# A change to a kernel

A Trainium2 kernel in raw Bass. Each change is traced through the code before it is run; then its result is given, and at the end why.

## The inputs

From the reference program:

~~~python
D_MODEL = 1024
BATCH = 1
SEQ = 512
DEPTH = 1
DEC_BATCH = 8
DEC_SEQ = 8
PAST_LEN = 2048
PAGE_SIZE = 128
A_GROUPS = ((128, 1), (512, 4), (2048, 16))
A_N_GROUPS = 3
A_HEADS = 8
A_HEAD_DIM = 64
A_WIDTH = A_HEADS * A_HEAD_DIM
A_STEPS = 128
A_BLOCK = 128
B_CHUNK = 128
B_GROUPS = 8
B_WIDTH = D_MODEL
B_GROUP_DIM = B_WIDTH // B_GROUPS
MOE_GROUPS = 4
MOE_EXPERTS_PER_GROUP = 4
MOE_EXPERTS = MOE_GROUPS * MOE_EXPERTS_PER_GROUP
MOE_TOP_K = 2
MOE_HIDDEN = 512
EPS = 1e-6
IN_COLS = 3 * A_N_GROUPS * A_WIDTH + 2 * B_WIDTH + 2 * D_MODEL
kernel_name = 'hybrid_dilated_attn_sgu_hmoe_step'
_drawn_inputs = setup_inputs
def setup_inputs(seed: int = 0) -> dict:
    key = jax.random.key(seed)
    ks = iter(jax.random.split(key, 40))
    def nrm(shape, scale):
        return jax.random.normal(next(ks), shape, jnp.float32) * scale
    L, D = DEPTH, D_MODEL
    x_prompt = nrm((BATCH, SEQ, D), 1.0)
    x_sample = nrm((DEC_BATCH, DEC_SEQ, D), 1.0)
    cache_kv_w128 = nrm((L, DEC_BATCH, min(A_GROUPS[0][0], PAST_LEN), 2, A_HEADS, A_HEAD_DIM), 1.0)
    cache_kv_w512 = nrm((L, DEC_BATCH, min(A_GROUPS[1][0], PAST_LEN), 2, A_HEADS, A_HEAD_DIM), 1.0)
    cache_kv_w2048 = nrm((L, DEC_BATCH, min(A_GROUPS[2][0], PAST_LEN), 2, A_HEADS, A_HEAD_DIM), 1.0)
    c_prompt = nrm((BATCH, D), 1.0)
    c_sample = nrm((DEC_BATCH, D), 1.0)
    return {
        'x_prompt': x_prompt,
        'x_sample': x_sample,
        'cache_kv_w128': cache_kv_w128,
        'cache_kv_w512': cache_kv_w512,
        'cache_kv_w2048': cache_kv_w2048,
        'c_prompt': c_prompt,
        'c_sample': c_sample,
        'w_ada': nrm((L, D, 6 * D), 0.5 * D ** -0.5),
        'b_ada': nrm((L, 6 * D), 0.02),
        'norm1_g': 1.0 + nrm((L, D), 0.05),
        'norm2_g': 1.0 + nrm((L, D), 0.05),
        'w_in': nrm((L, D, IN_COLS), D ** -0.5),
        'sgu_ln_g': 1.0 + nrm((L, B_WIDTH), 0.05),
        'sgu_ln_b': nrm((L, B_WIDTH), 0.02),
        'sgu_w': jnp.tril(nrm((L, B_GROUPS, B_CHUNK, B_CHUNK), B_CHUNK ** -0.5)),
        'sgu_b': 1.0 + nrm((L, B_GROUPS, B_CHUNK), 0.1),
        'w_pa': nrm((L, A_WIDTH, D), A_WIDTH ** -0.5),
        'w_pb': nrm((L, B_WIDTH, D), B_WIDTH ** -0.5),
        'w_o': nrm((L, D, D), D ** -0.5),
        'w_route_group': nrm((L, D, MOE_GROUPS), D ** -0.5),
        'b_route_group': nrm((L, MOE_GROUPS), 0.01),
        'w_route_expert': nrm((L, MOE_GROUPS, D, MOE_EXPERTS_PER_GROUP), D ** -0.5),
        'b_route_expert': nrm((L, MOE_GROUPS, MOE_EXPERTS_PER_GROUP), 0.01),
        'w_gate': nrm((L, MOE_EXPERTS, D, MOE_HIDDEN), D ** -0.5),
        'w_up': nrm((L, MOE_EXPERTS, D, MOE_HIDDEN), D ** -0.5),
        'w_down': nrm((L, MOE_EXPERTS, MOE_HIDDEN, D), MOE_HIDDEN ** -0.5),
        'normf_g': 1.0 + nrm((D,), 0.05),
        'w_ada_final': nrm((D, 2 * D), 0.5 * D ** -0.5),
        'b_ada_final': nrm((2 * D,), 0.02),
    }
def setup_inputs(seed=0):
    import zlib
    import numpy as np
    out = dict(_drawn_inputs(seed))
    spreads = {}
    factors = {'cache_kv_w128': 5.943,
     'cache_kv_w512': 2.905,
     'norm2_g': 3.394,
     'sgu_ln_b': 2.753,
     'sgu_b': 4.274,
     'b_route_group': 8.0,
     'b_route_expert': 8.0,
     'cache_kv_w2048': 4.329}
    for name, (base, spread) in spreads.items():
        noise = np.random.default_rng([zlib.crc32(name.encode()), seed]).standard_normal(out[name].shape)
        drawn = base * np.exp(spread * noise) if base else spread * noise
        out[name] = __import__('jax').numpy.asarray(drawn.astype(out[name].dtype))
    for name, factor in factors.items():
        out[name] = (out[name] * factor).astype(out[name].dtype)
    return out
~~~

## The kernel

This version passes the check below. Parts that the changes do not touch are left out, as marked.

~~~python
from contextlib import ExitStack
import numpy as np
import concourse.bass as bass
from concourse import mybir
F32 = mybir.dt.float32
F32R = mybir.dt.float32r
U32 = mybir.dt.uint32
ALU = mybir.AluOpType
ACT = mybir.ActivationFunctionType
AX = mybir.AxisListType
P = 128
D = 1024
KD = D // P
SEQ, NB, NT = 512, 8, 8
NS = NB * NT
TILES = 5
ROWS = [P] * 4 + [NS]
TOK = SEQ + NS
# ... lines 19 to 23 left out
CH = 512
# ... lines 25 to 30 left out
SLOT = 4096
# ... lines 32 to 44 left out
    at = 0
# ... lines 46 to 115 left out
def copy_keys(tp, KT, kTs, wait_keys_read):
    def copy(eng, unit, b, x):
# ... lines 118 to 122 left out
        if tp.users[u] == "act":
            unit.activation(dst[:, :, STEPS:KEYS], new, ACT.Copy)
# ... lines 125 to 128 left out
        if tp.users[u] == "act":
            unit.activation(dst[:, :, 0:STEPS], src, ACT.Copy).then_inc(tp.done(u), 1)
# ... lines 131 to 137 left out
        self.users, self.first = [], {}
    def stage(self, name, uses, user):
        self.first[name] = len(self.users)
# ... lines 141 to 153 left out
def build(nc, t, out):
    ctx = ExitStack()
    with ctx:
# ... lines 157 to 163 left out
        WK0 = MIX0 + TILES * D
        KEPT0 = WK0 + WORK
# ... lines 166 to 182 left out
        def at(start, *shape):
            return shaped(arena[:, start:start + int(np.prod(shape))], shape)
        laid = {}
        def part(start, *shape):
            n = int(np.prod(shape))
            if (start, n) not in laid:
                laid[start, n] = nc.alloc_sbuf_tensor_at(f"part_{start}_{n}", [P, n], F32R, offset=base + 4 * start)
# ... lines 190 to 198 left out
        mix = at(MIX0, TILES, D)
# ... lines 200 to 203 left out
        mod = at(WK0, 3, 2, D)
        gain1 = at(WK0 + 4096, D)
        lng, lnb = at(WK0 + 5120, D), at(WK0 + 6144, D)
        x0 = at(WK0 + 7168, TILES, D)
        obT, obT_lo = parts(WK0, KEPT0, KD, TOK)
        sguw = at(WK0 + 12288, H, P)
        sguT = at(WK0 + 13312, H, P)
        sguTs = at(WK0 + 14336, H, NS)
        crow = at(MIX0, D)
        modrow = at(MIX0 + 1024, CH)
        modbias = at(MIX0 + 2048, CH)
        junk1 = at(MIX0 + 3072, D)
        qn = at(MIX0, TILES, CH)
        kn = at(MIX0 + 2560, TILES, CH)
        vn = at(MIX0 + 5120, 4, CH)
        qT = at(MIX0 + 7168, 4, SEQ)
        kT = at(MIX0 + 9216, 4, SEQ)
        scs = [at(MIX0, H, 2 * P), at(MIX0 + 11264, H, 2 * P)]
        pT = at(MIX0 + 13312, 2, H, P)
        abias = at(MIX0 + 15360, 2, H, P)
        oe = at(MIX0 + 17408, 2, OW)
        cT, row_a = at(KEPT0 + 4608, KD, 32), at(KEPT0 + 4864, CH)
        rowbias = at(MIX0 + 18976, 2, CH)
        KT = at(MIX0, KT_SLOTS, 4, KEYS)
        om = at(MIX0 + 5440, AW)
        pT01, pT2, pTn = at(MIX0 + 5952, 2, P), at(MIX0 + 6208, 2, P), at(MIX0 + 6464, P)
        ssc = at(MIX0 + 6592, 2, 3, KEYS)
        sbias = at(MIX0 + 7408, 3, KEYS)
        vnew = at(MIX0 + 7816, 2, AW)
        Qm = at(MIX0 + 8840, 2 * 2048 + 16)
        oin = at(MIX0 + 12960, 4, 3 * OW)
        pnew = at(MIX0 + 19296, 3 * NT)
        gain = at(WK0 + 6144, D)
        sga = at(WK0 + 7168, TILES, D)
        x1 = sga
        mixT, mixT_lo = hT, hT_lo
        gt_tmp = at(WK0 + 14336, CH)
        hrow = at(MIX0, TILES, D)
        junk = at(KEPT0 + 6 * CH, D)
        h2T = at(HT0, KD, TOK)
        wrt = stat[:, 340:500].rearrange("p (k n) -> p k n", k=KD)
        brt = stat[:, 312:332]
        snm, sden, sf = (stat[:, 512 + 6 * n:518 + 6 * n].rearrange("p (b g) -> p b g", b=2) for n in range(3))
        smin = stat[:, 530:532]
        gp, w1, w2 = (stat[:, 540 + 5 * n:545 + 5 * n] for n in range(3))
        rounds_f = stat[:, 560:561]
        rounds_u = stat[:, 561:562].bitcast(U32)
        tok_u = stat[:, 600:620].bitcast(U32).rearrange("p (k i a) -> p k i a", k=2, i=TILES)
        row_u = stat[:, 570:580].bitcast(U32).rearrange("p (k i) -> p k i", k=2)
        slot_u = stat[:, 580:584].bitcast(U32).rearrange("p (b n) -> p b n", b=2)
        dest_u = stat[:, 584:588].bitcast(U32).rearrange("p (b n) -> p b n", b=2)
        RT0 = KEPT0 + 6 * CH + D
        def rt(start, *shape):
            return at(RT0 + start, *shape)
        lg, eg = rt(0, TILES, 20), rt(100, TILES, 4)
        eq4, cand4, on_g, on_1, on_2 = (rt(120 + 20 * n, TILES, 4) for n in range(5))
        esel, esel2 = rt(220, TILES, 4), rt(240, TILES, 4)
        sc5, id5, e1m, e2m = (rt(260 + 5 * n, TILES) for n in range(4))
        pick, m1, m2, mask, place = (rt(280 + 80 * n, TILES, 16) for n in range(5))
        rowf = rt(680, 2, TILES)
        tmp5 = rt(690, TILES, 4, 4)
        MOE_SLOTS = 6
        TAIL0 = MOE_SLOTS * SLOT
        xg = at(TAIL0, 2, D)
# ... lines 268 to 273 stand in the diff
            return at(first, 4, CH), *parts(first + HALF, first, 4, CH)
        yg = at(4 * SLOT, TILES, 2, D)
        junk_end = at(4 * SLOT + TILES * 2 * D, D)
        sgubT, sgubTs = stat[:, 640:648], stat[:, 648:656]
        ss, rs, lnr = stat[:, 152:157], stat[:, 160:165], stat[:, 168:173]
        bns = stat[:, 176:236].rearrange("p (i n) -> p i n", i=TILES)
        mv = stat[:, 240:250].rearrange("p (i n) -> p i n", i=TILES)
        nmin = stat[:, 176:208].rearrange("p (i h) -> p i h", i=4)
        fw, fd = (stat[:, a:a + 96].rearrange("p (i g h) -> p i g h", i=4, g=3) for a in (312, 408))
        KV_OUTS = [4, 4 + 10, 4 + 10 + 10]
        const_in, x_in, c_in = sem("const_in"), sem("x_in"), sem("c_in")
        slot_in = [sem(f"slot_in{i}") for i in range(SLOTS)]
        mm_filled, mm_act, mm_dve = sem("mm_filled"), sem("mm_act"), sem("mm_dve")
        tp_filled, tp_act, tp_dve = sem("tp_filled"), sem("tp_act"), sem("tp_dve")
        act_step, dve_step, pool_step = sem("act_step"), sem("dve_step"), sem("pool_step")
        silu_done = sem("silu_done")
        hi_done, lo_done = sem("hi_done"), sem("lo_done")
        turned_hi = sem("turned_hi")
        row_out, mod_in = sem("row_out"), sem("mod_in")
        ada_read, ada_out = sem("ada_read"), sem("ada_out")
        rowbias_in = [sem(f"rowbias_in{n}") for n in range(2)]
        q_zero, gain_used = sem("q_zero"), sem("gain_used")
        bias_zero, mix_out, mix_back = sem("bias_zero"), sem("mix_out"), sem("mix_back")
        bias_in, rowbias_zero = sem("bias_in"), sem("rowbias_zero")
        o_out = [sem(f"o_out{i}") for i in range(2)]
        stat_set = sem("stat_set")
        gain_in, sq_done, var_done, sqrt_done, hn_done = (sem(n) for n in (
            "gain_in", "sq_done", "var_done", "sqrt_done", "hn_done"))
        sgu_in, ln_in, lnvar, lnsqrt, vn_done, vout = (sem(n) for n in (
            "sgu_in", "ln_in", "lnvar", "lnsqrt", "vn_done", "vout"))
        sb_in, pn_ready = sem("sb_in"), sem("pn_ready")
        vnew_in = [sem(f"vnew_in{i}") for i in range(2)]
        q_spread, kt_read, s_max, s_exp, p_ready = (sem(n) for n in (
            "q_spread", "kt_read", "s_max", "s_exp", "p_ready"))
        def pair(name):
            return [sem(f"{name}{n}") for n in range(2)]
        half_in = [sem(f"half_in{n}") for n in range(MOE_SLOTS)]
        idx_in, xg_in, dest_in, y_out = pair("idx_in"), pair("xg_in"), pair("dest_in"), pair("y_out")
        x_filled, x_hi, x_lo, gate_read, gate_filled, sg_done, up_read, up_filled, ac_done = (sem(n) for n in (
            "x_filled", "x_hi", "x_lo", "gate_read", "gate_filled", "sg_done", "up_read", "up_filled", "ac_done"))
        at_filled, at_hi, at_lo, y0_filled, y1_filled, y0_out, y1_out, e_hi, e_lo = (sem(n) for n in (
            "at_filled", "at_hi", "at_lo", "y0_filled", "y1_filled", "y0_out", "y1_out", "e_hi", "e_lo"))
        sq3, var3, sqrt3, y_done, y_final = (sem(n) for n in ("sq3", "var3", "sqrt3", "y_done", "y_final"))
        yg_in = pair("yg_in")
        x2_done = sem("x2_done")
        pool_turn = sem("pool_turn")
        x1_in, x1_done, h2_done, rt_in, rt_exp_in, rt_exp, mask_done, rows_done, zero_out, tok_out = (
            sem(n) for n in ("x1_in", "x1_done", "h2_done", "rt_in", "rt_exp_in", "rt_exp", "mask_done", "rows_done",
                             "zero_out", "tok_out"))
        hn_scaled, vn_scaled = sem("hn_scaled"), sem("vn_scaled")
        y1_scaled = sem("y1_scaled")
        sq2, var2, sqrt2 = sem("sq2"), sem("var2"), sem("sqrt2")
        h2_out, xg_zero = sem("h2_out"), sem("xg_zero")
        kv_out, abias_in, scored, exped, oin_in, lse_dif, lse_exp, oc_done = (
            sem(n) for n in ("kv_out", "abias_in", "scored", "exped",
                             "oin_in", "lse_dif", "lse_exp", "oc_done"))
        mm = Ring([psum[:, b, :] for b in range(5)], mm_filled, mm_act, mm_dve)
        ada_bank = psum[:, 5, :]
        tp = Ring([psum[:, b, :] for b in (6, 7)], tp_filled, tp_act, tp_dve)
        tp.stage("c", 1, "dve")
        for s in range(2):
            mm.stage(f"shift{s}", 2, "act")
            mm.stage(f"scale{s}", 2, "dve")
        tp.stage("h", 2 * TILES, "dve")
        mm.stage("v", 2 * TILES, "act")
        tp.stage("sgu", 3, "dve")
        tp.stage("rep", 1, "dve")
        mm.stage("u", 2 * TILES, "act")
        mm.stage("sgu", 2 * TILES, "dve")
        tp.stage("ob", 2 * TILES, "dve")
        mm.stage("gb", 2 * TILES, "act")
        mm.stage("pb", 2 * TILES, "dve")
        GT = [(g, i, [i - 1, i] if g == 0 and i else [i]) for g in range(3) for i in range(4)]
        for g in range(3):
            if g == 0:
                mm.stage("q0", TILES, "act")
            mm.stage(f"k{g}", TILES, "dve")
            mm.stage(f"w{g}", TILES, "act")
            tp.stage(f"qk{g}", 2 * TILES, "act")
            for i in range(5):
                if i < 4:
                    mm.stage(f"s{g}{i}", 2 * len(GT[4 * g + i][2]), "dve")
                if i == 4 and g < 2:
                    mm.stage(f"q{g + 1}", TILES, "act")
                if i:
                    tp.stage(f"p{g}{i - 1}", 2 * len(GT[4 * g + i - 1][2]), "act")
                    mm.stage(f"o{g}{i - 1}", 1, "dve")
        PT_AT = 11
        KT_USER = ["act", "dve"] * 6 + ["act"]
# ... lines 363 to 385 left out
        modp, mods = dram("modp", (2, 3 * D)), dram("mods", (2, NS, 3 * D))
        mixd = dram("mixd", (TOK, D))
        h2d = dram("h2d", (TOK, D))
        yd = dram("yd", (2 * TOK + CAP, D))
# ... lines 390 to 406 left out
        def put_chunks(name, last, w, js, between=None):
            for j, pair_ in zip(js, last):
                for m, h in zip(pair_, halves(w, j)):
                    put(name, [m], h)
                    split[-1] = True
                    if between is not None:
# ... lines 413 to 418 left out
        def put_ada(G, count):
            w, _, col = ada[G]
            for _ in range(count):
# ... lines 422 to 468 left out
                eng.sem_inc(s, count)
        block = ctx.enter_context(nc.Block())
        def wait_slot_read(eng, n):
            last = slot_last[n]
            if isinstance(last, tuple):
                eng.wait_ge(ada_read if last[0] == "ada" else tp_filled, last[1] + 1)
            else:
                eng.wait_ge(mm_filled, last + 1)
        def wait_keys_read(eng, n):
            b, x = divmod(n, XT)
            quad = [x < x1_ for _, x1_ in QUADS].index(True)
            if quad == 3:
                eng.wait_ge(mm_filled, mm.first[f"ss{b}"] + 1)
            else:
                eng.wait_ge(kt_read, 3 * b + quad + 1)
        def store_rows(eng, G):
            eng.wait_ge(ada_out, G + 1)
            for j in range(4):
                r, at_ = 4 * (G - 1) + j, 32 * j
                cols = slice((r % 6) * CH, (r % 6 + 1) * CH)
                eng.dma_start(modp[r // 6:r // 6 + 1, cols], row_a[at_:at_ + 1, :]).then_inc(row_out, 16)
                eng.dma_start(mods[r // 6].rearrange("(b t) n -> b t n", t=NT)[:, :, cols],
                              row_a[at_ + 1:at_ + 9, :].unsqueeze(1).to_broadcast([NB, NT, CH])).then_inc(row_out, 16)
        @block.sync
        def _(sp):
            for n, src in enumerate(stream):
                if n >= SLOTS:
                    wait_slot_read(sp, n - SLOTS)
                if split[n]:
                    sp.dma_start(half_slot(n)[0], src).then_inc(slot_in[n % SLOTS], 16)
                else:
                    for part_, a in src if isinstance(src, list) else [(slice(0, src.shape[1]), src)]:
                        dst = slot(n).rearrange("p (k n) -> p k n", n=a.shape[-1])[:, part_, :]
                        sp.dma_start(dst, a).then_inc(slot_in[n % SLOTS], 16)
                for G in range(1, 4):
                    if n == S0[f"ada{G}"][-1] + SLOTS + 1:
                        store_rows(sp, G)
            def load(w, e, at_, h):
                src = w[bass.ds(e, 1)] if at_ < 4 else w[bass.ds(e, 1), :, h * CH:(h + 1) * CH]
                src = src.rearrange("a (k p) n -> p (a k) n", p=P)
                src = src[:, 4 * h:4 * h + 4, :] if at_ < 4 else src
                sp.dma_start(expert_half(at_ + h)[0], src).then_inc(half_in[at_ + h], 16)
            for at_ in range(4):
                last = max(n for n in range(N_SLOTS) if n % SLOTS == at_)
                wait_slot_read(sp, last)
                load(t[("w_gate", "w_up")[at_ // 2]][0], 0, at_ - at_ % 2, at_ % 2)
            sp.wait_ge(mm_filled, mm.first["rt"] + TILES)
            for h in range(2):
                load(t["w_down"][0], 0, 4, h)
            def next_pair(w, at_, read, n, e):
# ... lines 519 to 527 stand in the diff
                    one = (it % PAIRS) * 2 + 1 if par == 0 else ((it + 1) % PAIRS) * 2
                    two = ((it + 1) % PAIRS) * 2 + par
                    next_pair(t["w_up"][0], 2, UP_READ, n + 2, one)
                    next_pair(t["w_gate"][0], 0, GATE_READ, n + 2, two)
                    next_pair(t["w_down"][0], 4, DOWN_READ, n + 2, one)
            next_pair(t["w_up"][0], 2, UP_READ, rounds * E_ALL, E_ALL - 1)
            next_pair(t["w_down"][0], 4, DOWN_READ, rounds * E_ALL, E_ALL - 1)
        @block.gpsimd
        def _(pool):
            pool.dma_start(crow[0:1, :], t["c_prompt"]).then_inc(c_in, 16)
            pool.dma_start(crow[1:1 + NB, :], t["c_sample"]).then_inc(c_in, 16)
            pool.dma_start(cst[:, :], t["consts"]).then_inc(const_in, 16)
            pool.dma_start(x0[:, 0:4, :], t["x_prompt"][0].rearrange("(i p) d -> p i d", p=P)).then_inc(x_in, 16)
            pool.dma_start(x0[0:NS, 4, :], t["x_sample"].rearrange("b t d -> (b t) d")).then_inc(x_in, 16)
            pool.dma_start(gain1, t["norm1_g"].partition_broadcast(P)).then_inc(gain_in, 16)
            def load_biases(dst, G, signal):
                _, b, col = ada[G]
                for j in range(4):
                    c0 = col * ADA_COLS + j * CH
                    pool.dma_start(dst[32 * j:32 * j + 9, :], b[c0:c0 + CH].rearrange("(a n) -> a n", a=1
                                                                                     ).partition_broadcast(9)
                                   ).then_inc(signal, 16)
            def row_biases(G):
                if G == 1:
                    pool.memset(rowbias, 0.0).then_inc(rowbias_zero, 1)
                    pool.wait_ge(rowbias_zero, 1)
                if G == 3:
                    pool.wait_ge(ada_out, 2)
                load_biases(rowbias[:, (G - 1) % 2, :], G, rowbias_in[(G - 1) % 2])
            def load_modulation(norm):
                pool.wait_ge(row_out, 32 * (8, 12)[norm])
                for v, which in enumerate((2, 0, 1)):
                    cols = slice(v * D, (v + 1) * D)
                    pool.dma_start(mod[:, which, 0, :], modp[norm:norm + 1, cols].partition_broadcast(P)).then_inc(mod_in, 16)
                    pool.dma_start(mod[0:NS, which, 1, :], mods[norm, :, cols]).then_inc(mod_in, 16)
            pool.memset(modbias, 0.0).then_inc(bias_zero, 1)
            pool.wait_ge(bias_zero, 1)
            load_biases(modbias, 0, bias_in)
            pool.dma_start(slots_d, t["empty_slots"]).then_inc(zero_out, 16)
            pool.dma_start(tok_u.rearrange("p k i a -> p (k i a)"), t["token_places"]).then_inc(zero_out, 16)
            pool.wait_ge(zero_out, 32)
            pool.dma_start(sguw, t["sgu_w"][0].rearrange("g t s -> t g s")).then_inc(sgu_in, 16)
            pool.dma_start(stat[0:H, 384:512], t["sgu_b"][0]).then_inc(sgu_in, 16)
            pool.dma_start(lng, t["sgu_ln_g"].partition_broadcast(P)).then_inc(ln_in, 16)
            pool.dma_start(lnb, t["sgu_ln_b"].partition_broadcast(P)).then_inc(ln_in, 16)
            def add_shift(i, x, shift, scaled, done):
                n = ROWS[i]
                pool.wait_ge(scaled, i + 1)
                nc.gpsimd.tensor_tensor(x[0:n, :], x[0:n, :], shift[0:n, :], ALU.add).then_inc(done, 1)
            mm.wait_emptied(pool, mm.first["shift1"] + 1)
# ... lines 578 to 639 left out
            for i in range(TILES):
                pool.wait_ge(h2_done, i + 1)
                pool.dma_start(h2d[i * P:i * P + ROWS[i], :], hrow[0:ROWS[i], i, :]).then_inc(h2_out, 16)
            pool.wait_ge(gain_used, 1)
            pool.dma_start(gain, t["normf_g"].rearrange("(a n) -> a n", a=1).partition_broadcast(P)).then_inc(gain_in, 16)
            pool.wait_ge(h2_out, 16 * TILES)
# ... lines 646 to 658 left out
            def fetch(it, par, turned):
# ... lines 660 to 662 left out
                if turned is not None:
# ... lines 664 to 667 left out
            def scatter(row, after, par):
                pool.dma_start(dest_u[:, par, :], slots_d[bass.ds(row, CAP), :]).then_inc(dest_in[par], 16)
                pool.wait_ge(dest_in[par], after * 16)
                pool.wait_ge(y0_out, after * 2 + par)
                pool.wait_ge(y1_out, after * 2 + par)
                pool.wait_ge(y_out[1 - par], after * 16 if par == 0 else after * 16 + 16)
# ... lines 674 to 708 left out
        def _(pe):
# ... lines 710 to 722 left out
            def three_passes(out_, hi, lo, w_hi, w_lo, start, stop):
                nc.tensor.matmul(out_, hi, w_hi, start=start, stop=False)
                nc.tensor.matmul(out_, hi, w_lo, start=False, stop=False)
                last_product[0] = nc.tensor.matmul(out_, lo, w_hi, start=False, stop=stop)
# ... lines 727 to 738 left out
            def project(name, lhs, j, g=0, ada_from=None):
                for half in range(2):
                    for i in range(TILES):
                        half_product(name, lhs, j, g, half, i)
                    if ada_from is not None:
                        ada_step(g + 1, ada_from + half)
            def half_product(name, lhs, j, g, half, i):
                n = S0[name][2 * j + half]
                half_wait(n)
                _, w_hi, w_lo = half_slot(n)
# ... lines 749 to 751 left out
                for k in range(4):
                    hi, lo = ((x[:, 4 * half + k, SEQ:TOK] if i == 4 else perm(x[:, 4 * half + k, :], g, i))
                              for x in lhs)
                    three_passes(mm.bank(m)[0:ROWS[i], :], hi, lo, w_hi[:, k, :], w_lo[:, k, :],
# ... lines 756 to 999 left out
                    ins = nc.tensor.matmul(tp.bank(m)[:, 16 * i:16 * i + 16], c_("before") if own_tile else c_("ones"),
                                           mask[:, e, :], start=(e == 0), stop=last)
# ... lines 1002 to 1017 left out
            def hidden(par, bank, at_, h, split_to, done):
                pe.wait_ge(e_lo, split_to)
                _, w_hi, w_lo = expert_half(at_ + h)
# ... lines 1021 to 1029 left out
            def down(done, split_to):
                pe.wait_ge(at_lo, done)
                for c in range(2):
                    pe.wait_ge(e_lo, split_to + c)
                    pe.wait_ge((y0_out, y1_out)[c], done)
                    _, w_hi, w_lo = expert_half(4 + c)
# ... lines 1036 to 1042 left out
            hidden(0, GATE, 0, 0, 7, gate_read)
            hidden(0, GATE, 0, 1, 8, gate_filled)
            def expert(n, par, after):
                for c in range(2):
                    turn_tokens(1 - par, n + 1, after, c)
                hidden(par, UP, 2, 0, n * 6 + 9, up_read)
                hidden(par, UP, 2, 1, n * 6 + 10, up_filled)
                pe.wait_ge(x_lo, n * 2 + 4)
                pe.wait_ge(sg_done, n + 1)
                hidden(1 - par, GATE, 0, 0, n * 6 + 11, gate_read)
                turn_hidden(n + 1)
                hidden(1 - par, GATE, 0, 1, n * 6 + 12, gate_filled)
                down(n + 1, n * 6 + 13)
            expert(0, 0, 0)
            with pe.Fori(0, rounds * PAIRS - 1) as it:
                expert(it * 2 + 1, 1, it + 1)
                expert(it * 2 + 2, 0, it + 1)
# ... lines 1060 to 1065 left out
        def _(act):
# ... lines 1067 to 1071 left out
            def empty(ring, m, dst, n, func, scale=1.0, cols=CH, src=None):
                ring.wait_filled(act, m)
                nc.scalar.activation(dst, ring.bank(m)[0:n, 0:cols] if src is None else src, func,
                                     scale=scale).then_inc(ring.done(m), 1)
            parted = [0]
            def split_to(last):
                for n in range(parted[0], min(last + 1, N_SLOTS)):
                    if split[n]:
                        raw, hi, _ = half_slot(n)
                        act.wait_ge(slot_in[n % SLOTS], slot_total[n])
                        nc.scalar.activation(hi, raw, ACT.Copy).then_inc(hi_done, 1)
                    parted[0] = n + 1
            def turn_hi(first, u, n, dst):
                tp.wait_filled(act, first + u)
                nc.scalar.activation(dst, tp.bank(first + u)[:, 0:4 * n].rearrange("p (k n) -> p k n", k=4),
                                     ACT.Copy).then_inc(turned_hi, 1)
            def turn_in(first, u, n, dst):
                m = first + u
                empty(tp, m, dst, P, ACT.Copy, src=tp.bank(m)[:, 0:4 * n].rearrange("p (k n) -> p k n", k=4))
# ... lines 1091 to 1103 left out
            for s in range(2):
                w = (P, NS)[s]
                for j in range(2):
                    m = mm.first[f"shift{s}"] + j
                    empty(mm, m, mod[0:w, 0, s, j * CH:(j + 1) * CH], w, ACT.Copy)
# ... lines 1109 to 1138 left out
            def copy_q(g):
                for i in range(TILES):
# ... lines 1141 to 1143 left out
                    empty(mm, mm.first[f"q{g}"] + i, qn[0:n, i, :], n, ACT.Copy, scale=DH ** -0.5)
# ... lines 1145 to 1158 left out
            for g in range(3):
# ... lines 1160 to 1163 left out
                for i in range(TILES):
# ... lines 1165 to 1167 left out
                    ins = nc.scalar.activation(vn[:, i, :] if i < 4 else vs[0:NS, g, :], mm.bank(m)[0:n, :], ACT.Copy)
# ... lines 1169 to 1188 left out
            for b in range(NB + 2):
# ... lines 1190 to 1193 left out
                    for x in range(0, XT, 2):
                        key_copy(act, nc.scalar, b, x)
                if b >= 2:
                    u = tp.first[f"ot{b - 2}"]
                    tp.wait_filled(act, u)
                    nc.scalar.activation(oT[:, :, SEQ + (b - 2) * NT:SEQ + (b - 1) * NT],
                                         tp.bank(u)[:, 0:4 * NT].rearrange("p (j n) -> p j n", j=4),
                                         ACT.Copy).then_inc(tp_act, 1)
                if b < NB:
                    act.wait_ge(s_max, b + 1)
                    for g in range(3):
                        nc.scalar.activation(ssc[:, b % 2, g, :], ssc[:, b % 2, g, :], ACT.Exp,
                                             bias=snm[:, b % 2, g:g + 1],
                                             accum_out=sden[:, b % 2, g:g + 1])
                    nc.scalar.activation(sf[:, b % 2, :], sf[:, b % 2, :], ACT.Exp, scale=-1.0).then_inc(s_exp, 1)
                if b == 0:
                    act.wait_ge(lse_dif, 1)
                    nc.scalar.activation(fw, fw, ACT.Exp, scale=-1.0).then_inc(lse_exp, 1)
                if b == NB:
                    split_to(S0["ga1"][1])
                if b == 1:
                    act.wait_ge(row_out, 32 * 12)
                if 1 <= b <= 4:
                    turn_in(tp.first[f"o{b - 1}"], 0, P, oT[:, :, (b - 1) * P:b * P])
            split_to(S0["pa"][0])
            sigmoid_a(1)
            split_to(S0["wo"][2])
            for i in range(TILES):
                for half in range(2):
                    turn_hi(tp.first["mix"], 2 * i + half, ROWS[i],
                            mixT[:, 4 * half:4 * half + 4, i * P:i * P + ROWS[i]])
            split_to(S0["wo"][3])
            for i in range(TILES + 1):
                if i < TILES:
                    n = ROWS[i]
                    act.wait_ge(x1_done, i + 1)
                    if i:
                        act.wait_ge(sq2, i)
                    nc.scalar.activation(junk[0:n, :], x1[0:n, i, :], ACT.Square,
                                         accum_out=ss[0:n, i:i + 1]).then_inc(sq2, 1)
                if i:
                    act.wait_ge(var2, i)
                    nc.scalar.activation(rs[:, i - 1:i], rs[:, i - 1:i], ACT.Sqrt).then_inc(sqrt2, 1)
            for i in range(TILES):
                for half in range(2):
                    turn_in(tp.first["h2"], 2 * i + half, ROWS[i],
                            h2T[:, 4 * half:4 * half + 4, i * P:i * P + ROWS[i]])
            act.wait_ge(rt_exp_in, 1)
            nc.scalar.activation(eg, eg, ACT.Exp).then_inc(rt_exp, 1)
# ... lines 1243 to 1250 stand in the diff
                act.wait_ge(x_filled, n * 2 + c + 1)
                nc.scalar.activation(xgT[:, par, 4 * c:4 * c + 4, :],
                                     psum[:, c, :].rearrange("p (k n) -> p k n", k=4), ACT.Copy).then_inc(x_hi, 1)
            def hidden_high(done):
                act.wait_ge(at_filled, done)
                nc.scalar.activation(acT, psum[:, 4, :].rearrange("p (k n) -> p k n", k=4), ACT.Copy).then_inc(at_hi, 1)
            def silu(n):
                act.wait_ge(gate_filled, n + 1)
                nc.scalar.activation(sg, psum[:, 2, :], ACT.Silu).then_inc(sg_done, 1)
            def result(par, done, after):
                act.wait_ge(y_out[par], after * 16)
                for c, (filled, out_) in enumerate(((y0_filled, y0_out), (y1_filled, y1_out))):
                    act.wait_ge(filled, done + 1)
                    nc.scalar.activation(yb[:, par, c * CH:(c + 1) * CH], psum[:, 5 + c, :], ACT.Copy).then_inc(out_, 1)
            prime(act, 1, y0_out, y1_out)
            prime(act, 6, e_hi)
            for at_ in range(4):
                high(at_, 16)
# ... lines 1269 to 1279 stand in the diff
                high(2, n * 16 + 32)
# ... lines 1281 to 1287 stand in the diff
            last = rounds * E_ALL
            high(4, last * 16)
            high(5, last * 16)
            hidden_high(last)
            result(1, last, rounds * PAIRS)
            for i in range(TILES + 1):
                if i < TILES:
                    n = ROWS[i]
                    act.wait_ge(yg_in[i % 2], 16 * (i // 2 + 1))
                    nc.scalar.activation(yg[0:n, i, 0, :], yg[0:n, i, 0, :], ACT.Copy,
                                         scale=w1[0:n, i:i + 1]).then_inc(y1_scaled, 1)
                if i:
                    n = ROWS[i - 1]
                    act.wait_ge(x2_done, i)
                    if i > 1:
                        act.wait_ge(sq3, i - 1)
                    nc.scalar.activation(junk_end[0:n, :], x1[0:n, i - 1, :], ACT.Square,
                                         accum_out=ss[0:n, i - 1:i]).then_inc(sq3, 1)
                    act.wait_ge(var3, i)
                    nc.scalar.activation(rs[0:n, i - 1:i], rs[0:n, i - 1:i], ACT.Sqrt).then_inc(sqrt3, 1)
        @block.vector
        def _(dve):
            steps = [0]
            def own(ins):
                steps[0] += 1
                ins.then_inc(dve_step, 1)
                dve.wait_ge(dve_step, steps[0])
            V = nc.vector
            parted, turned_by_act = [0], [0]
            def split_to(last):
                for n in range(parted[0], min(last + 1, N_SLOTS)):
                    if split[n]:
                        raw, hi, lo = half_slot(n)
                        dve.wait_ge(hi_done, halves_to[n])
                        V.tensor_tensor(lo, raw, hi, ALU.subtract).then_inc(lo_done, 1)
                    parted[0] = n + 1
            def turn_lo(first, u, n, hi, lo):
                turned_by_act[0] += 1
                dve.wait_ge(turned_hi, turned_by_act[0])
                V.tensor_tensor(lo, tp.bank(first + u)[:, 0:4 * n].rearrange("p (k n) -> p k n", k=4), hi,
                                ALU.subtract).then_inc(tp_dve, 1)
            def turn_tile_lo(name, i, hi, lo):
                for half in range(2):
                    ks, cols = slice(4 * half, 4 * half + 4), slice(i * P, i * P + ROWS[i])
                    turn_lo(tp.first[name], 2 * i + half, ROWS[i], hi[:, ks, cols], lo[:, ks, cols])
            V.memset(stat[:, 152:256], 1.0).then_inc(stat_set, 1)
            dve.wait_ge(stat_set, 1)
            own(V.memset(cT, 0.0))
            m = tp.first["c"]
# ... lines 1337 to 1340 left out
            V.tensor_scalar(rs, ss, 1.0 / D, EPS, ALU.mult, ALU.add).then_inc(var_done, 1)
# ... lines 1342 to 1600 left out
            def variance(i):
                dve.wait_ge(sq2, i + 1)
                V.tensor_scalar(rs[:, i:i + 1], ss[:, i:i + 1], 1.0 / D, EPS, ALU.mult, ALU.add).then_inc(var2, 1)
# ... lines 1604 to 1638 left out
                n = ROWS[i]
                m = mm.first["rt"] + i
                mm.wait_filled(dve, m)
                V.tensor_tensor(lg[0:n, i, :], mm.bank(m)[0:n, 0:20], brt[0:n, :], ALU.add).then_inc(mm_dve, 1)
            mm.wait_emptied(dve, mm.first["rt"] + TILES - 1)
            iota4 = c_("iota")[:, 0:4].unsqueeze(1).to_broadcast([P, TILES, 4])
            def wide(a):
                return a.unsqueeze(2).to_broadcast([P, TILES, 4])
            def first_best(values, best, onehot):
                own(V.tensor_reduce(best, values, AX.X, ALU.max))
                own(V.tensor_tensor(eq4, values, wide(best), ALU.is_equal))
                own(V.scalar_tensor_tensor(out=cand4, in0=eq4, scalar=-99.0, in1=iota4, op0=ALU.mult, op1=ALU.add))
                own(V.tensor_reduce(id5, cand4, AX.X, ALU.min))
                own(V.tensor_scalar(id5, id5, 99.0, None, ALU.add))
                own(V.tensor_tensor(onehot, iota4, wide(id5), ALU.is_equal))
            first_best(lg[:, :, 0:4], sc5, on_g)
            V.tensor_tensor(eg, lg[:, :, 0:4], wide(sc5), ALU.subtract).then_inc(rt_exp_in, 1)
            own(V.tensor_tensor(tmp5, lg[:, :, 4:20].rearrange("p i (g e) -> p i g e", g=4),
                                on_g.unsqueeze(3).to_broadcast([P, TILES, 4, 4]), ALU.mult))
            own(V.tensor_reduce(esel, tmp5.rearrange("p i g e -> p i e g"), AX.X, ALU.add))
            first_best(esel, e1m, on_1)
            own(V.scalar_tensor_tensor(out=esel2, in0=on_1, scalar=NEG, in1=esel, op0=ALU.mult, op1=ALU.add))
            first_best(esel2, e2m, on_2)
            dve.wait_ge(rt_exp, 1)
            own(V.tensor_reduce(gp, eg, AX.X, ALU.add))
            own(V.reciprocal(gp, gp))
            V.tensor_tensor(w2, e2m, e1m, ALU.subtract).then_inc(rt_exp_in, 1)
            for on, mk in ((on_1, m1), (on_2, m2)):
                own(V.tensor_tensor(mk.rearrange("p i (g e) -> p i g e", g=4),
                                    on_g.unsqueeze(3).to_broadcast([P, TILES, 4, 4]),
                                    on.unsqueeze(2).to_broadcast([P, TILES, 4, 4]), ALU.mult))
            own(V.tensor_tensor(mask, m1, m2, ALU.add))
            V.tensor_tensor(mask, mask, c_("valid").unsqueeze(2).to_broadcast([P, TILES, 16]), ALU.mult).then_inc(mask_done, 1)
            dve.wait_ge(rt_exp, 2)
            own(V.tensor_scalar(w1, w2, 1.0, None, ALU.add))
            own(V.reciprocal(w1, w1))
            own(V.tensor_tensor(w1, w1, gp, ALU.mult))
            own(V.tensor_tensor(w2, w2, w1, ALU.mult))
            m = tp.first["pos"]
            tp.wait_filled(dve, m)
            own(V.tensor_tensor(place, tp.bank(m)[:, 0:80].rearrange("p (i e) -> p i e", e=16),
                                c_("ebase").unsqueeze(1).to_broadcast([P, TILES, 16]), ALU.add))
            own(V.tensor_reduce(rounds_f, tp.bank(m)[:, 80:96], AX.X, ALU.max))
            own(V.tensor_scalar(sc5, c_("iota")[:, 0:TILES], float(CAP), rounds_f, ALU.mult, ALU.is_lt))
            own(V.tensor_reduce(rounds_f, sc5, AX.X, ALU.add))
            own(V.tensor_scalar(rounds_f, rounds_f, 1.0, None, ALU.max))
            V.tensor_copy(rounds_u, rounds_f).then_inc(tp_dve, 1)
            for k, mk in enumerate((m1, m2)):
                own(V.tensor_tensor(pick, place, mk, ALU.mult))
# ... lines 1688 to 1695 stand in the diff
                dve.wait_ge(x_hi, n * 2 + c + 1)
                V.tensor_tensor(xgT_lo[:, par, 4 * c:4 * c + 4, :], psum[:, c, :].rearrange("p (k n) -> p k n", k=4),
                                xgT[:, par, 4 * c:4 * c + 4, :], ALU.subtract).then_inc(x_lo, 1)
            def hidden_low(done):
                dve.wait_ge(at_hi, done)
                V.tensor_tensor(acT_lo, psum[:, 4, :].rearrange("p (k n) -> p k n", k=4), acT,
                                ALU.subtract).then_inc(at_lo, 1)
            def gated(done):
                dve.wait_ge(up_filled, done + 1)
                dve.wait_ge(sg_done, done)
                V.tensor_tensor(ac, psum[:, 3, :], sg, ALU.mult).then_inc(ac_done, 1)
            prime(dve, 6, e_lo)
            for at_ in range(4):
# ... lines 1709 to 1726 stand in the diff
            last = rounds * E_ALL
            low(4, last * 6 + 5)
            gated(last)
            low(5, last * 6 + 6)
            hidden_low(last)
            scale_gain(1)
            def add_experts(i):
                n, s = ROWS[i], i // 4
                y1, y2 = yg[0:n, i, 0, :], yg[0:n, i, 1, :]
                x = x1[0:n, i, :]
                dve.wait_ge(y1_scaled, i + 1)
                own(V.scalar_tensor_tensor(out=y1, in0=y2, scalar=w2[0:n, i:i + 1], in1=y1, op0=ALU.mult, op1=ALU.add))
                own(V.tensor_tensor(y1, y1, mod[0:n, 2, s, :], ALU.mult))
                V.tensor_tensor(x, x, y1, ALU.add).then_inc(x2_done, 1)
                dve.wait_ge(x2_done, i + 1)
                own(V.tensor_tensor(y1, x, mod[0:n, 1, s, :], ALU.mult))
            def last_norm(i):
                n, s = ROWS[i], i // 4
                x = x1[0:n, i, :]
                dve.wait_ge(sqrt3, i + 1)
                own(V.reciprocal(rs[0:n, i:i + 1], rs[0:n, i:i + 1]))
                V.scalar_tensor_tensor(out=x, in0=yg[0:n, i, 0, :], scalar=rs[0:n, i:i + 1], in1=mod[0:n, 0, s, :],
                                       op0=ALU.mult, op1=ALU.add).then_inc(y_done, 1)
            for i in range(TILES + 1):
                if i < TILES:
                    add_experts(i)
                if i:
                    last_norm(i - 1)
                if i < TILES:
                    n = ROWS[i]
                    dve.wait_ge(sq3, i + 1)
                    V.tensor_scalar(rs[0:n, i:i + 1], ss[0:n, i:i + 1], 1.0 / D, EPS, ALU.mult, ALU.add).then_inc(var3, 1)
_INS = ["x_prompt", "x_sample", "cache_kv_w128", "cache_kv_w512", "cache_kv_w2048", "c_prompt", "c_sample", "w_ada",
        "b_ada", "norm1_g", "norm2_g", "w_in", "sgu_ln_g", "sgu_ln_b", "sgu_w", "sgu_b", "w_pa", "w_pb", "w_o",
        "w_route_group", "b_route_group", "w_route_expert", "b_route_expert", "w_gate", "w_up", "w_down", "normf_g",
        "w_ada_final", "b_ada_final"]
_OUTS = [(1, SEQ, D), (NB, NT, D)] + [(1, 1, min(w, SEQ), 2, H, DH) for w in WINS] + [(1, NB, NT, 2, H, DH)] * 3 + [
    (1, NB, NT, D)]
def kernel(**inputs):
    import numpy as _np
    import concourse.bacc as _bacc
    from concourse import mybir as _mybir
    from concourse.bass_utils import run_bass_kernel_spmd as _run
    nc = _bacc.Bacc("TRN2", target_bir_lowering=False, num_devices=1)
    arrays, t = {}, {}
    given = {name: _np.ascontiguousarray(inputs[name]) for name in _INS}
    given |= {"consts": constants(), "pbias": prompt_bias(), "sbias": sample_bias(),
              "empty_slots": empty_slots(), "token_places": token_places()}
    for name, a in given.items():
# ... lines 1776 to 1785 left out
~~~

## The check

Each version is built for the chip and then run in the instruction-level simulator with its race detector on. The run must end, and the outputs must be finite and agree with the reference within bounds. A version can fail by a data race, a semaphore race, a deadlock, NaN or inf, wrong values, a read of memory that it has not written, or a refusal by the build. The simulator fills memory that was never written with NaN and refuses most reads of bytes that still belong to an earlier tile.

## Change 1, to the kernel above

~~~diff
--- before.py
+++ after.py
@@ -268,6 +268,7 @@
         yb = at(TAIL0 + 2 * D, 2, D)
         acT, acT_lo = parts(TAIL0 + 4 * D, TAIL0 + 4 * D + CH, 4, P)
         sg, ac = at(TAIL0 + 5 * D, CH), at(TAIL0 + 5 * D + CH, CH)
+        ahead = [at(WK0 + 12288, 4, CH), at(TAIL0 + 2 * D, 4, CH)]
         xgT, xgT_lo = parts(KEPT0, KEPT0 + 2 * D, 2, KD, P)
         def expert_half(n):
             first = n * SLOT
@@ -519,9 +520,12 @@
                 for h in range(2):
                     sp.wait_ge(read[h], n)
                     load(w, e, at_, h)
+            gate1 = t["w_gate"][0][1].rearrange("(k p) n -> p k n", p=P)
+            sp.dma_start(ahead[0], gate1[:, 0:4, :]).then_inc(half_in[0], 16)
+            sp.wait_ge(h2_out, 16 * TILES)
+            sp.dma_start(ahead[1], gate1[:, 4:8, :]).then_inc(half_in[1], 16)
             GATE_READ, UP_READ, DOWN_READ = (gate_read, gate_filled), (up_read, up_filled), (y0_filled, y1_filled)
             rounds = rounds_of(sp)
-            next_pair(t["w_gate"][0], 0, GATE_READ, 1, 1)
             with sp.Fori(0, rounds * PAIRS - 1) as it:
                 for par in range(2):
                     n = it * 2 + par
@@ -1243,8 +1247,9 @@
             act.wait_ge(rt_exp_in, 2)
             nc.scalar.activation(w2, w2, ACT.Exp).then_inc(rt_exp, 1)
             rounds = rounds_of(act)
-            def high(at_, loads):
-                raw, hi, _ = expert_half(at_)
+            def high(at_, loads, raw=None):
+                slot_raw, hi, _ = expert_half(at_)
+                raw = slot_raw if raw is None else raw
                 act.wait_ge(half_in[at_], loads)
                 nc.scalar.activation(hi, raw, ACT.Copy).then_inc(e_hi, 1)
             def tokens_high(par, n, c):
@@ -1269,11 +1274,13 @@
             for c in range(2):
                 tokens_high(0, 0, c)
             silu(0)
-            def expert(n, par, after):
+            def expert(n, par, after, gate_raw=(None, None)):
                 for c in range(2):
                     tokens_high(1 - par, n + 1, c)
-                high(0, n * 16 + 32)
-                high(1, n * 16 + 32)
+                for h in range(2):
+                    if gate_raw[h] is not None:
+                        act.wait_ge((gate_read, gate_filled)[h], 1)
+                    high(h, n * 16 + 32, gate_raw[h])
                 high(4, n * 16 + 16)
                 hidden_high(n + 1)
                 high(5, n * 16 + 16)
@@ -1281,7 +1288,7 @@
                 silu(n + 1)
                 high(3, n * 16 + 32)
                 result(par, n + 1, after)
-            expert(0, 0, 1)
+            expert(0, 0, 1, ahead)
             with act.Fori(0, rounds * PAIRS - 1) as it:
                 expert(it * 2 + 1, 1, it + 1)
                 expert(it * 2 + 2, 0, it + 2)
@@ -1688,8 +1695,9 @@
                 own(V.tensor_reduce(rowf[:, k, :], pick, AX.X, ALU.add))
             V.tensor_copy(row_u, rowf).then_inc(rows_done, 1)
             rounds = rounds_of(dve)
-            def low(at_, made):
-                raw, hi, lo = expert_half(at_)
+            def low(at_, made, raw=None):
+                slot_raw, hi, lo = expert_half(at_)
+                raw = slot_raw if raw is None else raw
                 dve.wait_ge(e_hi, made)
                 V.tensor_tensor(lo, raw, hi, ALU.subtract).then_inc(e_lo, 1)
             def tokens_low(par, n, c):
@@ -1709,18 +1717,18 @@
                 low(at_, at_ + 7)
             for c in range(2):
                 tokens_low(0, 0, c)
-            def expert(n, par):
+            def expert(n, par, gate_raw=(None, None)):
                 for c in range(2):
                     tokens_low(1 - par, n + 1, c)
-                low(0, n * 6 + 11)
-                low(1, n * 6 + 12)
+                for h in range(2):
+                    low(h, n * 6 + 11 + h, gate_raw[h])
                 gated(n + 1)
                 low(4, n * 6 + 13)
                 hidden_low(n + 1)
                 low(5, n * 6 + 14)
                 low(2, n * 6 + 15)
                 low(3, n * 6 + 16)
-            expert(0, 0)
+            expert(0, 0, ahead)
             with dve.Fori(0, rounds * PAIRS - 1) as it:
                 expert(it * 2 + 1, 1)
                 expert(it * 2 + 2, 0)
~~~

### Trace

1. The hunks, in order.
 - Layout: adds `ahead`, a list of two [P, 4, CH] views (2048 words each). They start at WK0+12288 and at TAIL0+2*D.
 - Sync queue: two direct loads of gate expert 1 go into `ahead`, incrementing `half_in[0]` and `half_in[1]`. A wait `h2_out >= 16 * TILES` stands between them. The `next_pair(..., GATE_READ, 1, 1)` is removed.
 - Scalar `high`: optional `raw`.
 - Scalar `expert`: a loop over h = 0, 1 that adds waits on `gate_read` and `gate_filled` >= 1 when `gate_raw[h]` is set. `expert(0, 0, 1, ahead)` sets it.
 - Vector `low`: optional `raw`. Vector `expert`: the counts 11 and 12 become `n * 6 + 11 + h`. `expert(0, 0, ahead)` passes the buffers.

2. Space of `ahead[0]`. `x1 = sga = at(WK0 + 7168, TILES, D)` ends at WK0+12288, exactly where `ahead[0]` begins, and `gt_tmp` begins at WK0+14336, exactly where it ends. Inside it lie `sguw` (12288 to 13312) and `sguT` (13312 to 14336). These are inputs of the SGU stages. Could they still be read? The Sync queue has passed `mm_filled >= mm.first["rt"] + TILES`, which needs the router matmuls, and on TensorE matmuls start and complete in program order. The SGU products come earlier in that stream. This closes for the printed users.

3. Space of `ahead[1]`. TAIL0 = 6*4096 = 24576, so the view is words 26624 to 28672, the same words as `yb = at(TAIL0 + 2 * D, 2, D)`. `acT` starts at TAIL0+4*D = 28672, so it is untouched. The MIX0 constant is left out, so overlap with `hrow = at(MIX0, TILES, D)` cannot be computed. The new wait is evidently for `hrow`: the pool stores five tiles with 16 each, and 80 is the full total of all five, so no partial set can meet it. The PE reads of `hrow` precede the last router product.

4. Does Scalar's `result` overwrite `ahead[1]` while Vector still reads it? In `expert(0, 0, 1, ahead)`, `result(0, 1, 1)` writes `yb[:, 0, :]` after `y0_filled >= 2`. `down(1, 13)` on PE waits `e_lo >= 13`. The counts on `e_lo` are 6 primed, 10 after the four initial halves, 11 after `low(0)`, 12 after `low(1)`, 13 after `low(4)`. The value 13 therefore means the read of `ahead[1]` by `low(1)` has finished. Scalar's own read is in `high(1, ...)`, whose `e_hi` was awaited by that `low(1)`. The second half, `yb[:, 1, :]`, is written later still. Closed by `pe.wait_ge(e_lo, split_to + c)`.

5. Is the write of `hi` for expert 1 safe against PE reading expert 0? The raw data no longer goes through the slot, so the old protection by the Sync queue's wait is gone. Scalar now has `act.wait_ge((gate_read, gate_filled)[h], 1)`. PE raises these after `hidden(0, GATE, 0, 0, 7, gate_read)` and the second half, the same counts that the removed `next_pair` used with n = 1. The `lo` part shares words with the raw view (`parts(first + HALF, first, 4, CH)`). Vector writes it after `dve.wait_ge(e_hi, made)`, with made = 11 and 12 behind Scalar's two `high` calls. Closed.

6. Next loads into slot 0. In the first loop trip n = 0, `next_pair(t["w_gate"][0], 0, GATE_READ, n + 2, two)` waits for `gate_read >= 2` and `gate_filled >= 2`. PE reaches 2 only after `hidden(1, GATE, 0, 0, 11, ...)` and its partner, which need `e_lo` 11 and 12. Expert 1's `lo` and `hi` have been read by then. The load brings `half_in[0]` to 48, which `high(0, n * 16 + 32)` wants at n = 1. A middle trip repeats this, one load per count, and the last trip has the same relation. No count is short, so no deadlock arises here.

7. Now the completion count at the start. The first load is `load(t["w_gate"][0], 0, 0, 0)`, giving `half_in[0]` +16, into slot 0. Scalar consumes it with `high(0, 16)`, whose line is `act.wait_ge(half_in[at_], loads)`. The old second load was behind `sp.wait_ge(read[h], n)` with n = 1. `gate_read >= 1` needs PE's product, which needs `low(0)`, which needs `high(0, 16)` finished. The first DMA had landed and been consumed before the second was issued.

8. In the new code, between the first load and `sp.dma_start(ahead[0], ...).then_inc(half_in[0], 16)`, the Sync queue waits only on slot reads and `mm_filled >= mm.first["rt"] + TILES`, then issues the two `w_down` halves. Does any of these imply that the first load landed? The slot reads and router products concern earlier data. Scalar's first expert split comes after `rt_exp_in >= 2`, later than the router fill, and PE does not need it for the router. Nothing printed makes the Sync queue await `half_in[0] >= 16` or anything after `high(0, 16)`.

9. Could queue order supply the missing order? Both DMAs are issued from SP. The Trainium skill's DMA page says that completion is not FIFO per issuing engine, that data descriptors on one engine may finish their writes out of order, and that two DMAs in flight on one semaphore can meet a wait by mixed increments. It asks for one semaphore per in-flight slot. So `half_in[0] >= 16` can be met by increments of the `ahead[0]` load, or a mix, while slot 0 of expert 0 is incomplete. Program order on SP does not close it.

10. The same for `half_in[1]`. The wait on `h2_out` orders the pool's stores only, not the load of expert 0's half 1. `high(1, 16)` is exposed in the same way. Elsewhere the kernel pairs semaphores (`rowbias_in`, `vnew_in`, `idx_in`, `yg_in`), awaits a sum or holds the next load behind the use of the earlier one, so this use is different in kind. The later wait for 32 is a full sum of both loads and is sound.

11. Operands: `ahead` is an SBUF view of the arena, like `raw`. `gate1[:, 0:4, :]` is [128, 4, 512], matching [P, 4, CH], and the second half covers k = 4 to 8. Scalar Copy and Vector subtract keep their shapes. `high(h, 32, gate_raw[h])` sees both loads complete before reading `ahead`, so no unwritten read arises from it.

12. Weighing. Buffers, reuse of `yb`, the slot write-after-read and the counts close. The fault is that `half_in[0]` and `half_in[1]` each get a second DMA increment unordered with Scalar's waits for 16. By timing the first load will usually have landed, so values would probably be right, but a detector working on ordering would object to the wait. The same gap also leaves the raw read of slot 0 formally unordered, with the semaphore as the cause. The forecast is a semaphore race, with some doubt whether the detector treats same-queue increments as ordered.

Verdict before the run: it fails with a semaphore race (chance of passing: 17 in 100).

### Result

The version failed with a semaphore race.

~~~text
SemaphoreRace: Activation (I-7727) waits for semaphore $156 half_in0 >= 16, which can be met by SP (I-322) (incremented it to 16) and also by SP (I-336) (incremented it to 32): on hardware the wait may pass after either.
~~~

## Trying a fix

Steps 7 to 10 found it: SP (I-322) is expert 0's load, SP (I-336) the `ahead[0]` load, and Activation (I-7727) is `high(0, 16)`. `half_in[1]` has the same gap. Each second load must be issued after the first load's full count; a Sync wait supplies that and keeps the early buffers.

~~~diff
--- before.py
+++ after.py
@@ -522,6 +522,8 @@
                     load(w, e, at_, h)
             gate1 = t["w_gate"][0][1].rearrange("(k p) n -> p k n", p=P)
+            sp.wait_ge(half_in[0], 16)
             sp.dma_start(ahead[0], gate1[:, 0:4, :]).then_inc(half_in[0], 16)
             sp.wait_ge(h2_out, 16 * TILES)
+            sp.wait_ge(half_in[1], 16)
             sp.dma_start(ahead[1], gate1[:, 4:8, :]).then_inc(half_in[1], 16)
             GATE_READ, UP_READ, DOWN_READ = (gate_read, gate_filled), (up_read, up_filled), (y0_filled, y1_filled)
~~~

Each second increment is now ordered after the increments that the wait for 16 counts, so it may land before Scalar's wait without harm. The totals of 32 and 48 stay. The new waits depend only on loads already issued, so they add no deadlock. The remaining risk is an overlap of `ahead` with a user in a left-out line, such as an early access of `yb`, which the first message could have hidden. Chance of passing: 80 in 100.

The patched version passed the check.

The pass confirms that the two waits remove the message; the patched version was not run on a chip. The patch cures the fault and keeps both `ahead` buffers, but gives up the overlap of each early load with expert 0's load of the same half. "Each second load must be issued after the first load's full count" is too strong: separate semaphores, declared beside `half_in`, would also do, with the later counts on `half_in[0]` and `half_in[1]` lowered by 16.

## Why change 1 failed

A wait for at least a count is safe from a later increment that is ordered after the wait, or after the increments that the wait counted. The removed `next_pair(..., GATE_READ, 1, 1)` gave that order for both halves through the counts that PE raises. A chip could be harmed (not run): by the Trainium skill's DMA page, two DMAs in flight on one semaphore can satisfy a wait before the first has landed.

The trace in hindsight. The forecast was right. Steps 7 to 9 decided it, and they hold. Step 10's second exposure, on `half_in[1]`, is not named by the message; the patched version mends both halves in one run, so neither was tested alone. Step 2's list of what lies inside `ahead[0]` is incomplete: `WK0 = MIX0 + TILES * D`, so the view begins at MIX0+17408, where `oe` begins, and it also covers part of `oin`, `pnew` and part of `rowbias`. Its "This closes for the printed users" therefore claims more than it examined. Step 2 also rested on left-out PE lines for the order of the SGU products, and step 3 guessed the purpose of the `h2_out` wait, since the MIX0 constant is left out. Step 12's doubt, whether same-queue increments count as ordered, is settled: the checker objects. The patched version keeps both `ahead` buffers where they were, so the check found no fault in their placement.

To carry over. When a DMA is moved earlier to prefetch, check whether the wait it lost was what kept it behind an earlier DMA on the same semaphore; if so, the early load needs its own semaphore, or must be ordered either after the earlier load's full count or after the wait that counts it, or that wait must take the full sum of both loads, because order on the SP queue is not completion order.
